# A change to a kernel

A Trainium2 kernel in raw Bass. Each change is traced through the code before it is run; then its result is given, and at the end why.

## The inputs

From the reference program:

~~~python
D_MODEL = 1024
BATCH = 1
SEQ = 256
DEPTH = 2
A_HEADS = 4
A_HEAD_DIM = 128
D_A = A_HEADS * A_HEAD_DIM
CHUNK = 128
B_GROUPS = 4
D_B = D_MODEL - D_A
B_CONV = 3
D_IN_AB = 2 * D_A + 3 * D_B
D_RNN = D_MODEL
LRU_HEADS = 8
LRU_HEAD_DIM = D_RNN // LRU_HEADS
C_CONV = 4
LRU_C = 8.0
N_GROUPS = 4
EXPERTS_PER_GROUP = 8
N_EXPERTS = N_GROUPS * EXPERTS_PER_GROUP
TOP_K = 2
D_EXPERT = 512
MOE_BLOCK = 128
N_EVEN = (DEPTH + 1) // 2
N_ODD = DEPTH // 2
EPS = 1e-6
POOL_WINDOWS = (2, 4, 8, 16)
POOL_GROUPS = len(POOL_WINDOWS)
POOL_GROUP_DIM = D_MODEL // 8
POOL_DIM = POOL_GROUPS * POOL_GROUP_DIM
POOL_WMAX = max(POOL_WINDOWS)
HEAD_DIM = 64
N_Q_HEADS = D_MODEL // 128
N_KV_HEADS = 2
GQA_GROUP = N_Q_HEADS // N_KV_HEADS
ATTN_DIM = N_Q_HEADS * HEAD_DIM
KV_DIM = N_KV_HEADS * HEAD_DIM
WINDOW = 128
BLOCK = 128
ROPE_THETA = 500000.0
ROT_DIM = HEAD_DIM // 4
N_BRANCHES = 2
IN_DIM = POOL_DIM + ATTN_DIM + 2 * KV_DIM + N_BRANCHES * D_MODEL
D_FF = 2816
def setup_inputs(seed=0):
    out = dict(first_inputs(seed))
    for name, value in second_inputs(seed + 1).items():
        if name != "x":
            out[name + "_2"] = value
    return out
def setup_inputs(seed=0):
    import zlib
    import numpy as np
    out = dict(_drawn_inputs(seed))
    spreads = {}
    factors = {'c_b_a': 8.0,
     'c_b_x': 5.849,
     'moe_b_rg': 4.089,
     'q_norm_2': 8.0,
     'k_norm_2': 8.0,
     'sinks_2': 46.118}
    for name, (base, spread) in spreads.items():
        noise = np.random.default_rng([zlib.crc32(name.encode()), seed]).standard_normal(out[name].shape)
        drawn = base * np.exp(spread * noise) if base else spread * noise
        out[name] = __import__('jax').numpy.asarray(drawn.astype(out[name].dtype))
    for name, factor in factors.items():
        out[name] = (out[name] * factor).astype(out[name].dtype)
    return out
~~~

## The kernel

This version passes the check below. Parts that the changes do not touch are left out, as marked.

~~~python
import numpy as np
import concourse.bass as bass
from concourse import mybir
from concourse.alu_op_type import AluOpType as ALU
F32 = mybir.dt.float32
I32 = mybir.dt.int32
BF16 = mybir.dt.bfloat16
F32R = mybir.dt.float32r
ACTF = mybir.ActivationFunctionType
X = mybir.AxisListType.X
P = 128
D = 1024
KD = D // P
T = 256
TT = T // P
# ... lines 16 to 20 left out
D_EXP = 512
# ... lines 22 to 39 left out
EXP_F = KD * D_EXP
WORK_F = 8912
SCRATCH_F = 10080
def constant_table():
# ... lines 44 to 46 left out
    parts.append(("before", (i[:, None] < i[None, :]) * 1.0))
# ... lines 48 to 78 left out
def dense_chunks():
# ... lines 80 to 99 left out
    for l in range(2):
        for s, w in ((f"f1{l}", "w_ffn1"), (f"m{l}", None), (f"f2{l}", "w_ffn2")):
            if w:
# ... lines 103 to 105 left out
                continue
# ... lines 107 to 112 left out
class Signal:
# ... lines 114 to 116 left out
    def up(self, *event):
        self.n += self.step
        self.at[event] = self.n
        return self.sem
    def value(self, event):
        return self.step if self.known is None else self.known[event]
class Waiting:
    def __init__(self, e):
        self.e, self.seen = e, {}
    def wait_ge(self, signal, *event):
        value = signal.value(event)
        if self.seen.get(signal.name, 0) < value:
            self.seen[signal.name] = value
            self.e.wait_ge(signal.sem, value)
def build(nc, a, out, known):
    G, V, S, TE = nc.gpsimd, nc.vector, nc.scalar, nc.tensor
    PE, ACT, DVE, POOL, SP = (Waiting(e) for e in (nc.tensor, nc.scalar, nc.vector, nc.gpsimd, nc.sync))
# ... lines 134 to 139 left out
    products = signal("products")
    rounded = signal("rounded")
    acted = signal("acted")
    remainder = signal("remainder")
    vec = signal("vec")
# ... lines 145 to 168 left out
    xflat, _ = place("xT", KD * T)
    hflat, _ = place("hT", KD * T)
    xT, hT = k_view(xflat, T), k_view(hflat, T)
# ... lines 172 to 174 left out
    both = [place(n, KD)[0] for n in ("gain_both", "gain_squared")]
# ... lines 176 to 198 left out
    ps = nc.alloc_psum_tensor("ps", [P, 8, 512], F32)
    bank = [ps[:, b, :] for b in range(8)]
# ... lines 201 to 244 left out
    U, L = N_HEADS, T + EDGE
# ... lines 246 to 259 left out
    sq = of_tokens(p1)
# ... lines 261 to 265 left out
    squares_of_moe = view(work, EXP_F, KD)
    y_halves = [k_view(place(f"y_{h}", KD * T, F32R, work_at + 4 * j * KD * T)[0], T) for j, h in enumerate(("hi", "lo"))]
    ms = small_q[:, 0:TT * U].rearrange("p (a u) -> p a u", a=TT)
# ... lines 269 to 278 left out
    AS_LOADED = [key for key, _, split in chunks
# ... lines 280 to 291 left out
    STAGES = ["ab", "moe0", "lru", "moe1", "f10", "m0", "f20", "f11", "m1", "f21"]
    LATER = STAGES[4:]
    AS_COLUMNS = ("ab", "m0", "m1")
    ROUTED = {"moe0": 0, "moe1": 1}
    before = dict(zip(STAGES, ["in"] + STAGES))
    GAIN = {"ab": small_of("norm_mix_g", 0, KD), "moe0": small_of("norm_ffn_g", 0, KD),
            "lru": small_of("norm_mix_g", KD, KD), "moe1": small_of("norm_ffn_g", KD, KD)}
    for l in range(2):
        GAIN[f"f1{l}"] = small_of("ln_ffn1_2", l * KD, KD)
        GAIN[f"m{l}"] = small_of("ln_mix_2", l * KD, KD)
        GAIN[f"f2{l}"] = small_of("ln_ffn2_2", l * KD, KD)
    GAIN["f10"] = both[0]
    FINAL = small_of("norm_final_g")
    def after_of(s):
        return STAGES[STAGES.index(s) + 1] if s != STAGES[-1] else None
# ... lines 307 to 311 left out
    def x_event(s, q):
        p = before[s]
# ... lines 314 to 318 left out
    def seq(ins, *event):
        ins.then_inc(vec.up(*event), 1)
        DVE.e.wait_ge(vec.sem, vec.n)
        DVE.seen[vec.name] = vec.n
    def pool_seq(ins, *event):
        ins.then_inc(pooled.up(*event), 1)
# ... lines 325 to 334 left out
    def places(l):
# ... lines 336 to 346 left out
        last, after = {}, []
        for n, where in enumerate(taken):
            after.append(last.get(where))
            last[where] = n
        return taken, after, last
    PLACES = [places(l) for l in range(2)]
    def matrix_event(l, pr, s):
        ring, i = PLACES[l][0][pr * RING + s]
        at = {"a": 0, "b": 3, "x": 6, "w": 9}[ring] + i
        return (expert_ring + extra + further_places)[at], (matrix_loaded + extra_loaded + further_loaded)[at]
    FURTHER = [expert_ring[0:3] + expert_ring[4:6] + [extra[EXTRA[l][1][0] // 2]] for l in range(2)]
    def read_by(l, n):
        pr, s = divmod(n, RING)
        return ("gu", l, pr, s // 2) if s < 4 else ("down", l, pr)
    def last_of(l, *where):
# ... lines 362 to 367 stand in the diff
            if emptied[b]:
                PE.wait_ge(*emptied[b])
            emptied[b] = by
        def keep_awake(n, b):
            if emptied[b]:
                PE.wait_ge(*emptied[b])
            for _ in range(n):
                mm(bank[b], zeros[:, 0:P], zeros[:, :], start=True, stop=True)
        def triple(o, w, x, start, stop, **kw):
            mm(o, w[0], x[0], start=start, stop=False, **kw)
            mm(o, w[0], x[1], start=False, stop=False, **kw)
            return mm(o, w[1], x[0], start=False, stop=stop, **kw)
        def square_mean(s, b):
            claim(b, acted, "rms", s)
# ... lines 382 to 385 left out
                for tt in range(TT):
                    for j in range(2):
                        ins = mm(bank[b][:, T + tt:T + tt + 1], square_sum[:, j * T + tt * P:j * T + (tt + 1) * P],
                                 C("mean")[:, 0:1], start=j == 0, stop=j == 1)
            if s == "f10":
                PE.wait_ge(vec, "final_sum")
                ins = mm(bank[b][:, T:2 * T], C("mean"), final_sum, start=True, stop=True)
            ins.then_inc(products.up("ms", s), 1)
        def tile_products(key, b, ready, x=h_halves, ks=range(KD)):
            w = weights(key)
            for f in range(2):
# ... lines 397 to 403 stand in the diff
            w = weights(key)
            PE.wait_ge(remainder, key, 1)
            for tt in range(TT):
                for k in range(KD):
                    PE.wait_ge(remainder, "h", s, k)
                    ins = triple(bank[b][:, tt * CHUNK:(tt + 1) * CHUNK],
                                 [h[:, k, tt * P:(tt + 1) * P] for h in h_halves],
                                 [v[:, :, k, :] for v in w], k == 0, k == KD - 1)
            ins.then_inc(products.up(key, 1), 1)
        def h_of(s):
            return lambda k: (remainder, "h", s, k)
        def project(s, first, ready, ks=range(KD), x=h_halves):
# ... lines 416 to 422 stand in the diff
                if j and after in ROUTED:
                    logits(after, j - 1)
            if after in ROUTED:
                sums_of_tokens(after, 3)
                logits(after, 3)
        def logits(s, q):
            l, n = ROUTED[s], N_GROUPS + N_EXP
            if q == 0:
                PE.wait_ge(routers_loaded, "routers")
                claim(6, vec, "lg", l)
                claim(7, vec, "lg", l)
            if q == 2:
                sums_of_tokens(s, 2)
            for k in (2 * q, 2 * q + 1):
                PE.wait_ge(vec, "h", s, k)
                for tt in range(TT):
                    ins = mm(bank[6 + tt][:, 0:n], hT[:, k, tt * P:(tt + 1) * P], w_route[l][:, k, :],
                             start=k == 0, stop=k == KD - 1)
            if q == 3:
                ins.then_inc(products.up("route", l), 1)
        def sums_of_tokens(s, q):
            if q == 2:
# ... lines 445 to 459 stand in the diff
            claim(1, acted, "v", 0)
            first_token_products(("ab", 0), 1)
            claim(2, acted, "v", 1)
            token_products(("ab", 1), 2, "ab")
            PE.wait_ge(consts_loaded)
            square_mean("ab", 0)
            out_of = [("us", 0), ("us", 1), ("gc", 0), ("gc", 1), ("gx", 0), ("gx", 1), ("yb", 0), ("yb", 1)]
            for j, b in enumerate((3, 4, 5, 6, 7, 1, 3, 4)):
                claim(b, vec, *out_of[j])
                tile_products(("ab", 2 + j), b, h_of("ab"))
                if j == 1:
                    PE.wait_ge(vec, "ws", NA - 1)
                    claim(2, acted, "wsT")
# ... lines 473 to 475 left out
                if j == 6:
                    PE.wait_ge(vec, "ln", 1)
                    claim(0, vec, "ya", 1)
                    claim(2, vec, "ya", 3)
# ... lines 480 to 485 left out
        def lru():
            wa, wx = (k_view(slot(("lru", n))[:, 0:KD * P], P) for n in ("c_w_a", "c_w_x"))
            def gates(g):
                for m in range(2):
                    claim(2 + m, acted, "tanh", g, m)
# ... lines 491 to 495 left out
            for j, b in enumerate((0, 1, 2, 0)):
                claim(b, vec, "xr_in", j)
                if j:
                    tile_products(("lru", j), b, h_of("lru"))
# ... lines 500 to 505 left out
            for j in range(4):
                if j < 2:
                    gates(j)
                elif j == 2:
                    gates(2)
                    gates(3)
                claim(4 + j, vec, "scaled_gate", j)
                tile_products(("lru", 4 + j), 4 + j, h_of("lru"))
            project("lru", 8, lambda k: (remainder, "gy", k // 2))
        def as_loaded(key, b, ready, x):
            w = k_view(slot(key), CHUNK)
            PE.wait_ge(dense_loaded[place_of[key]], *key)
            for f in range(2):
                for k in range(KD):
                    PE.wait_ge(*ready(k))
# ... lines 521 to 533 left out
        def moe(l):
            s = f"moe{l}"
            for b in range(4):
                claim(1 + b, acted, "h_tok", l, b)
                for j in range(4):
                    i = 4 * b + j
                    ins = TE.transpose(bank[1 + b][:, j * P:(j + 1) * P],
                                       hT[:, i % KD, (i // KD) * P:(i // KD + 1) * P], C("ident"))
                ins.then_inc(products.up("h_tok", s, b), 1)
            PE.wait_ge(vec, "chosen", l)
            claim(7, vec, "ranked", l)
            b7 = bank[7]
            mm(b7[:, 0:N_EXP], C("before"), chosen[:, 0, :], start=True, stop=True)
            mm(b7[:, N_EXP:2 * N_EXP], C("ones"), chosen[:, 0, :], start=True, stop=False)
            mm(b7[:, N_EXP:2 * N_EXP], C("before"), chosen[:, 1, :], start=False, stop=True)
# ... lines 549 to 565 left out
        def gate_up(pr, m, matrix, ks=range(KD)):
            half = D_EXP // 2
            for k in ks:
                for x in range(2):
                    w = k_view(matrix[x], D_EXP)
                    for hf in range(2):
                        c = (2 * x + hf) * CAP
                        ins = mm(bank[2 + pr][c:c + CAP, m * half:(m + 1) * half],
                                 xs[:, k, (2 * pr + x) * CAP:(2 * pr + x + 1) * CAP],
                                 w[:, k, hf * half:(hf + 1) * half], start=k == 0, stop=k == KD - 1)
# ... lines 576 to 595 left out
        def quad(l, qd):
            PE.wait_ge(vec, "pick", l, qd)
            claim(0, acted, "xs", l, qd)
            gather(0).then_inc(products.up("gather", l, qd, 0), 1)
            claim(1, vec, "xs", l, qd)
            gather(1).then_inc(products.up("gather", l, qd, 1), 1)
            PE.wait_ge(acted, "xs", l, qd)
            for pr in range(2):
                claim(2 + pr, vec, "hid", l, qd, pr)
                for m in range(2):
                    if 2 * qd + pr == LAST_PAIR and m == 1:
                        last_up(l, pr)
                        continue
                    matrix = []
                    for x in range(2):
                        where, event = matrix_event(l, 2 * qd + pr, 2 * m + x)
                        PE.wait_ge(event, l, 2 * qd + pr, 2 * m + x)
                        matrix.append(where)
                    if pr + m == 0:
                        for i in range(PARTS):
# ... lines 616 to 620 left out
                            elif qd == 0:
                                ins.then_inc(products.up("gu", l, 0, 0, i), 1)
                        claim(5, acted, "spread", l, qd)
                        PE.wait_ge(vec, "pick_g", l, qd)
                        transposes(5, pick_g).then_inc(products.up("pickT", l, qd), 1)
                        continue
                    gate_up(pr, m, matrix).then_inc(products.up("gu", l, 2 * qd + pr, m), 1)
                PE.wait_ge(vec, "hid", l, qd, pr)
                claim(4, vec, "hidT", l, qd, pr)
                transposes(4, hid[pr]).then_inc(products.up("hidT", l, qd, pr), 1)
                PE.wait_ge(vec, "hidT", l, qd, pr)
                if pr == 0:
                    claim(6, acted, "y", l, qd)
                    claim(7, vec, "y", l, qd)
                if 2 * qd + pr == LAST_PAIR:
                    last_down(l, pr)
                    continue
                matrix = []
                for x in range(2):
                    where, event = matrix_event(l, 2 * qd + pr, 4 + x)
                    PE.wait_ge(event, l, 2 * qd + pr, 4 + x)
# ... lines 642 to 646 left out
            for q, b in enumerate((5, 0, 1, 4)):
                claim(b, vec, "mx", l, qd, q)
# ... lines 649 to 695 left out
        def ffn(s):
            def gate_up_of(g):
                claim(2 * (g % 2), vec, "gate", s, g)
                if (s, "g", g) in AS_LOADED:
                    first_products(s, 2 * (g % 2))
                else:
                    tile_products((s, "g", g), 2 * (g % 2), h_of(s))
                claim(2 * (g % 2) + 1, vec, "up", s, g)
                tile_products((s, "u", g), 2 * (g % 2) + 1, h_of(s))
                if g == 0:
                    square_mean(s, 3)
            def down(g):
# ... lines 708 to 715 left out
                for n, (f, k) in enumerate(steps):
                    PE.wait_ge(remainder, key, f)
                    ins = triple(bank[4 + k // 2][:, (k % 2) * T:(k % 2 + 1) * T], [v[:, f, k, :] for v in w],
# ... lines 719 to 721 left out
                    elif not last and k == KD - 1:
                        ins.then_inc(products.up(key, f), 1)
            gate_up_of(0)
            for q in range(4):
                claim(4 + q, vec, "x", s, q)
# ... lines 727 to 730 left out
        def mix(l):
            s = f"m{l}"
            for j in range(13):
                b = 1 + j if j < 3 else 6 + j % 2
                if j < 3:
                    claim(b, acted, "qkv", s, j)
# ... lines 737 to 739 left out
                else:
                    claim(b, vec, *(("u", s, j) if j < 5 else ("scaled", s, j)))
                    tile_products((s, j), b, h_of(s))
                if j == 7:
                    PE.wait_ge(vec, "rope", s)
                    for tt in range(TT):
                        for j0, j1 in ((0, 4), (4, 5)):
                            bq = 1 + 2 * tt + j0 // 4
                            claim(bq, acted, "qkT", s, tt, j0)
# ... lines 749 to 752 left out
                if j == 8:
                    PE.wait_ge(acted, "qkT", s, 1, 4)
                    for b in range(6):
                        claim(b, vec, "score", s, *((1, b) if b < 4 else (0, b - 4)))
# ... lines 757 to 764 left out
                if j == 11:
# ... lines 766 to 768 left out
                    for b in range(2):
                        claim(b, vec, "poolY", s, 2 * b + 1)
# ... lines 771 to 779 left out
            for b in range(6):
                claim(PT_BANK[b], *((acted if b % 2 == 0 else vec), "pT", s, b))
# ... lines 782 to 791 left out
            claim(2, acted, "oT", s, 0)
            claim(3, acted, "oT", s, 1)
# ... lines 794 to 807 left out
        def branch(s, br, i):
# ... lines 809 to 813 left out
            claim(b, vec, "merge", s, br, i)
# ... lines 815 to 829 left out
        if key in (("ab", 0), ("ab", 1)) or (key[0][0] == "m" and key[1] in (0, 1, 2)):
# ... lines 831 to 834 left out
    def act_program(_):
# ... lines 836 to 839 left out
            probes[0] += 1
            S.activation(probe[:, :], C("eps"), function).then_inc(acted.up("probe", probes[0]), 1)
        def hi(key, halves=(0, 1)):
            ACT.wait_ge(dense_loaded[place_of[key]], *key)
            for f in halves:
                if turn[key] >= 2:
                    ACT.wait_ge(products, *used(halved[turn[key] - 2], f))
                if key[0] in ("lru", "f10"):
                    ACT.wait_ge(products, *last_of(0 if key[0] == "lru" else 1, "b", turn[key] % 2))
                S.copy(half_of(key, f, 0), tile_of(slot(key), key, f)).then_inc(rounded.up(key, f), 1)
# ... lines 850 to 855 stand in the diff
            ACT.wait_ge(*x_event(s, q))
            if s == "lru":
                ACT.wait_ge(products, *last_of(0, "b", 2))
            elif s == "f10":
                ACT.wait_ge(products, *last_of(1, "b", 2))
                ACT.wait_ge(vec, "gain_both")
            elif halves_free[s]:
                ACT.wait_ge(products, *halves_free[s])
            for k in (2 * q, 2 * q + 1):
                S.activation(h_halves[0][:, k, :], xT[:, k, :], ACTF.Copy, scale=GAIN[s][:, k:k + 1]).then_inc(
                    rounded.up("h", s, k), 1)
        def whole(s):
            for k in range(KD):
# ... lines 869 to 871 left out
                S.activation(whole_h[:, k, :], xT[:, k, :], ACTF.Copy, scale=GAIN[s][:, k:k + 1]).then_inc(
                    acted.up("whole", s, k), 1)
        def squares(s):
            if s in hT_free:
                ACT.wait_ge(*hT_free[s])
            elif s != "ab":
                ACT.wait_ge(products, "ms", before[s])
            for q in range(4):
                S.activation(pair(hT, q), pair(xT, q), ACTF.Square).then_inc(acted.up("sq", s, q), 1)
        def rms_later(s, b):
            ACT.wait_ge(products, "ms", s)
            n = T + TT if s in AS_COLUMNS else T
            S.activation(root[:, 0:n], bank[b][:, 0:n], ACTF.Sqrt, bias=C("eps")).then_inc(acted.up("rms", s), 1)
        def ab():
# ... lines 886 to 891 left out
            table(ACTF.Sqrt)
# ... lines 893 to 897 left out
            for j in range(2):
                ACT.wait_ge(products, ("ab", j), 1)
                for tt in range(TT):
                    c = slice(j * CHUNK, (j + 1) * CHUNK)
                    ins = S.activation(v_tok_ab[:, tt, c], bank[1 + j][:, tt * CHUNK:(tt + 1) * CHUNK], ACTF.Gelu_apprx_tanh,
                                       scale=of_token[:, tt:tt + 1], accum_out=ab_stat[:, 2 * tt + j:2 * tt + j + 1])
                ins.then_inc(acted.up("v", j), 1)
            for j in range(2):
                hi(("ab", 4 + j))
                ACT.wait_ge(vec, "us", j)
                S.activation(pair(ab_y, j), pair(ab_y, j), ACTF.Gelu_apprx_tanh).then_inc(acted.up("u", j), 1)
# ... lines 909 to 911 left out
            for tt in range(TT):
                ACT.wait_ge(acted, "v", 1)
                ins = S.activation(ab_cen[:, tt, :], v_tok_ab[:, tt, :], ACTF.Square, bias=ab_stat[:, 4 + tt:5 + tt],
# ... lines 915 to 918 left out
            S.activation(ab_stat[:, 8:10], ab_stat[:, 8:10], ACTF.Sqrt).then_inc(acted.up("std"), 1)
# ... lines 920 to 927 left out
        def project(s, first, ahead):
            after = after_of(s)
            for j in range(4):
                if j:
                    (gained if after in LATER else square_for_tokens)(after, j - 1)
                if j < len(ahead):
                    hi(ahead[j])
            (gained if after in LATER else square_for_tokens)(after, 3)
            if after in LATER:
                squares(after)
        def lru():
# ... lines 939 to 942 left out
            table(ACTF.Sqrt)
# ... lines 944 to 947 left out
            def first_tap(j):
                ACT.wait_ge(vec, "xr_in", j)
                for c in (2 * j, 2 * j + 1):
                    ins = S.activation(lru_xr[:, c, :], lru_pad[:, c, 0:T], ACTF.Identity, bias=small_of("c_conv_b", c, 1),
                                       scale=small_of("c_conv_w", c, 1))
                ins.then_inc(acted.up("tap", j), 1)
            def gates(g):
                for m in range(2):
                    ACT.wait_ge(products, "gate", g, m)
                    ACT.wait_ge(vec, "half_b")
                    for f in range(2):
                        h = 2 * g + f
                        ins = S.activation((lru_ra, lru_bx)[m][:, h, :], bank[2 + m][:, f * T:(f + 1) * T],
                                           ACTF.Tanh, bias=lru_cst[:, 4 + m, h:h + 1], scale=0.5)
                    ins.then_inc(acted.up("tanh", g, m), 1)
                ACT.wait_ge(acted, "tanh", g, 0)
                for h in (2 * g, 2 * g + 1):
                    less = lru_cst[:, 1, h:h + 1]
                    ins = S.activation(hT[:, h, :], lru_ra[:, h, :], ACTF.Tanh, bias=less, scale=less)
                ins.then_inc(acted.up("less", g), 1)
                ACT.wait_ge(acted, "less", g)
                for h in (2 * g, 2 * g + 1):
                    c = lru_cst[:, 0, h:h + 1]
                    ins = S.activation(lru_ra[:, h, :], lru_ra[:, h, :], ACTF.Exp, bias=c, scale=c)
# ... lines 972 to 974 left out
                S.activation(pair(lru_xr, g), pair(lru_ra, g), ACTF.Square).then_inc(acted.up("ra_squared", g), 1)
# ... lines 976 to 987 left out
            for g in range(4):
                ACT.wait_ge(vec, "factor", g)
                S.activation(pair(hT, g), pair(hT, g), ACTF.Sqrt).then_inc(acted.up("root", g), 1)
            for j in range(4):
                ACT.wait_ge(vec, "scaled_gate", j)
                S.activation(pair(lru_gate, j), pair(lru_gate, j), ACTF.Gelu_apprx_tanh).then_inc(acted.up("gelu", j), 1)
# ... lines 994 to 998 left out
        def moe(l):
            s = f"moe{l}"
            for tt in range(TT):
                ACT.wait_ge(products, "ms", s, tt)
                S.activation(root[:, T + tt:T + tt + 1], bank[5 * tt][:, 0:1], ACTF.Sqrt, bias=C("eps")).then_inc(
# ... lines 1004 to 1006 left out
            for b in range(4):
                S.activation(h_tok[:, 4 * b * P:4 * (b + 1) * P], bank[1 + b], ACTF.Copy,
                             scale=of_token[:, b // 2:b // 2 + 1]).then_inc(acted.up("h_tok", l, b), 1)
            table(ACTF.Exp)
            g = lg[:, :, 0:N_GROUPS]
            ACT.wait_ge(vec, "shifted", l)
            S.activation(g, g, ACTF.Exp).then_inc(acted.up("exp_g", l), 1)
            ACT.wait_ge(vec, "second", l)
            S.activation(gmx[:, :, 4:5], gmx[:, :, 4:5], ACTF.Exp).then_inc(acted.up("exp_e", l), 1)
            if l == 0:
                ACT.wait_ge(vec, "lam")
                S.activation(lru_cst[:, 1, :], lru_cst[:, 2, :], ACTF.Exp).then_inc(acted.up("lam"), 1)
# ... lines 1019 to 1025 left out
        def silu_of(pr):
            return S.activation(silu_g[pr], bank[2 + pr][:, 0:D_EXP // 2], ACTF.Silu)
# ... lines 1028 to 1064 left out
        def ffn(s):
# ... lines 1066 to 1072 left out
            def silu(n):
                ACT.wait_ge(vec, "gate", s, n)
                S.activation(silu_f[n % 2], silu_f[n % 2], ACTF.Silu).then_inc(acted.up("silu", s, n), 1)
# ... lines 1076 to 1096 left out
            if s != "f21":
                after = STAGES[STAGES.index(s) + 1]
                hi((after, 0) if after[0] == "m" else (after, "g", 0))
                for q in range(4):
                    gained(after, q)
                squares(after)
        def rms_final():
            ACT.wait_ge(vec, "mean_of")
            S.activation(mean_of, mean_of, ACTF.Sqrt, bias=C("eps")).then_inc(acted.up("rms_final"), 1)
        def exps(s, blk):
            nm, sk, sm = stat[:, 0:8], stat[:, 16:24], stat[:, 24:32]
            ACT.wait_ge(vec, "max", s, blk)
            for h in range(N_Q):
                S.activation(prob[blk][:, h, :], prob[blk][:, h, :], ACTF.Exp, bias=nm[:, h:h + 1],
                             accum_out=sm[:, h:h + 1])
            S.activation(sk, sk, ACTF.Exp).then_inc(acted.up("exp", s, blk), 1)
        def heads_of(s, j):
            ACT.wait_ge(products, (s, j), 1)
            for tt in range(TT):
                src = bank[1 + j][:, tt * CHUNK:(tt + 1) * CHUNK]
                if j < 2:
                    dst = qk[:, tt, 0:N_Q, :].rearrange("p (i g) c -> p i g c", g=2)[:, :, j, :]
                    ins = S.activation(dst, src.rearrange("p (i c) -> p i c", i=4), ACTF.Copy, scale=of_token[:, tt:tt + 1])
                else:
                    S.activation(qk[:, tt, N_Q:U, :].rearrange("p u c -> p (u c)"), src[:, 0:P], ACTF.Copy,
                                 scale=of_token[:, tt:tt + 1])
                    ins = S.activation(v_tok[:, tt, :], src[:, P:2 * P], ACTF.Copy, scale=of_token[:, tt:tt + 1])
            ins.then_inc(acted.up("qkv", s, j), 1)
        def mix(l):
            s = f"m{l}"
            hi((s, 1))
            for j in range(13):
# ... lines 1129 to 1138 left out
                if j >= 5:
                    c = 2 * (j - 5)
                    ACT.wait_ge(vec, "scaled", s, j)
                    S.activation(sig[:, c:c + 2, :], sig[:, c:c + 2, :], ACTF.Tanh, scale=0.5).then_inc(acted.up("sig", s, j), 1)
                if j == 3:
                    ACT.wait_ge(acted, "qkv", s, 2)
                    S.activation(sq.rearrange("p a u c -> p (a u) c"), qk.rearrange("p a u c -> p (a u) c"),
                                 ACTF.Square).then_inc(acted.up("qk_sq", s), 1)
                    mf = ms.rearrange("p a u -> p (a u)")
                    ACT.wait_ge(vec, "qk_ms", s)
                    S.activation(mf, mf, ACTF.Sqrt).then_inc(acted.up("qk_rms", s), 1)
# ... lines 1150 to 1180 left out
    def dve_program(_):
        def lo(key, halves=(0, 1)):
# ... lines 1183 to 1186 left out
        def lo_pair(event, halves, src, q):
            DVE.wait_ge(rounded, *event)
            V.tensor_tensor(pair(halves[1], q), pair(src, q), pair(halves[0], q).bitcast(F32),
                            ALU.subtract).then_inc(remainder.up(*event), 1)
        def less(s, q):
            for k in (2 * q, 2 * q + 1):
                DVE.wait_ge(rounded, "h", s, k)
                DVE.wait_ge(*x_event(s, q))
                V.scalar_tensor_tensor(h_halves[1][:, k, :], xT[:, k, :], GAIN[s][:, k:k + 1], h_halves[0][:, k, :].bitcast(F32),
                                       ALU.mult, ALU.subtract).then_inc(remainder.up("h", s, k), 1)
        def sum_squares(s):
            DVE.wait_ge(acted, "sq", s, 1)
            if s not in ("ab", "lru", "f10"):
                DVE.wait_ge(products, "ms", before[s])
            seq(V.tensor_tensor(square_sum, hflat[:, 0:2 * T], hflat[:, 2 * T:4 * T], ALU.add))
            for q in (2, 3):
                DVE.wait_ge(acted, "sq", s, q)
                seq(V.tensor_tensor(square_sum, square_sum, hflat[:, 2 * q * T:2 * (q + 1) * T], ALU.add),
                    *(("ss", s) if q == 3 else ()))
        def reciprocal_later(s):
            DVE.wait_ge(acted, "rms", s)
            n = T + TT if s in AS_COLUMNS else T
            seq(V.reciprocal(root_inverse[:, 0:n], root[:, 0:n]), "rinv", s)
        def add_to_x(s, q, b, scale):
            if s == "f10":
# ... lines 1212 to 1221 stand in the diff
                    less(after_of(s), j)
                else:
                    for k in (2 * j, 2 * j + 1):
                        DVE.wait_ge(vec, "x", s, j)
                        V.tensor_scalar(hT[:, k, :], xT[:, k, :], GAIN[after_of(s)][:, k:k + 1], None, ALU.mult).then_inc(
                            vec.up("h", after_of(s), k), 1)
        def entry():
            V.memset(zeros[:, :], 0.0).then_inc(vec.up("zeros"), 1)
            DVE.wait_ge(small_loaded)
            V.tensor_tensor(both[0], FINAL, small_of("ln_ffn1_2", 0, KD), ALU.mult).then_inc(vec.up("gain_both"), 1)
            V.tensor_tensor(both[1], FINAL, FINAL, ALU.mult).then_inc(vec.up("gain_squared"), 1)
            lambdas()
        def ab():
# ... lines 1235 to 1248 left out
            for j, b in enumerate((3, 4)):
# ... lines 1250 to 1252 left out
                if j == 0:
                    DVE.wait_ge(acted, "v", 1)
                    parts = ab_stat[:, 0:4].rearrange("p (a j) -> p a j", j=2)
                    seq(V.tensor_tensor(less_mean, parts[:, :, 0], parts[:, :, 1], ALU.add))
                    seq(V.tensor_scalar(less_mean, less_mean, -1.0 / D_A, None, ALU.mult), "less_mean")
            for j, b in enumerate((5, 6)):
                DVE.wait_ge(products, ("ab", 4 + j), 1)
                seq(V.tensor_tensor(pair(ab_acc, j), two(bank[b]), over_tiles(rinv_squared), ALU.mult), "gc", j)
                if j == 0:
                    DVE.wait_ge(acted, "var")
                    seq(V.tensor_scalar(std, ab_stat[:, 6:8], 1.0 / D_A, EPS, ALU.mult, ALU.add), "var")
# ... lines 1264 to 1266 left out
            for tt in range(TT):
                v = v_tok_ab[:, tt, :]
                V.tensor_scalar(v, v, less_mean[:, tt:tt + 1], less_std[:, tt:tt + 1], ALU.add, ALU.mult).then_inc(
                    vec.up("ln", tt), 1)
            for j, b in enumerate((7, 1)):
                DVE.wait_ge(products, ("ab", 6 + j), 1)
                seq(V.tensor_tensor(ab_gx[:, 2 * j:2 * j + 2, PAD_B:], two(bank[b]), pair(ab_acc, j), ALU.mult), "gx", j)
                for c in (2 * j, 2 * j + 1):
                    seq(V.tensor_scalar(ab_acc[:, c, :], ab_gx[:, c, 0:T], small_of("b_conv_w", c, 1), None, ALU.mult))
                    for tap in (1, 2):
                        seq(V.scalar_tensor_tensor(ab_acc[:, c, :], ab_gx[:, c, tap:tap + T],
                                                   small_of("b_conv_w", tap * NA + c, 1), ab_acc[:, c, :], ALU.mult, ALU.add))
# ... lines 1279 to 1287 left out
            for h in range(NA):
                m = bank[h // 2 * 2][:, (h % 2) * T:(h % 2 + 1) * T].rearrange("p (c t) -> p c t", c=TT)
                bias = small_of("a_ws_b", h * P, P).unsqueeze(1).to_broadcast([P, TT, P])
                seq(V.scalar_tensor_tensor(mixed[:, h, :].rearrange("p (c t) -> p c t", c=TT), m, small_of("a_ln_g", h, 1), bias,
                                           ALU.mult, ALU.add))
# ... lines 1293 to 1303 left out
        def decay():
# ... lines 1305 to 1307 left out
            seq(V.tensor_scalar(s, y, 2.0, None, ALU.add))
# ... lines 1309 to 1312 left out
            seq(V.tensor_scalar(pol, s2, 1.0 / (2 * terms + 1), 1.0 / (2 * terms - 1), ALU.mult, ALU.add))
            for n in range(terms - 2, -1, -1):
                seq(V.tensor_tensor(pol, pol, s2, ALU.mult))
                seq(V.tensor_scalar(pol, pol, 1.0 / (2 * n + 1), None, ALU.add))
            seq(V.tensor_tensor(pol, pol, s, ALU.mult))
            seq(V.tensor_scalar(s, lam, 0.0, None, ALU.min))
            seq(V.scalar_tensor_tensor(pol, pol, -2.0, s, ALU.mult, ALU.add))
# ... lines 1320 to 1323 left out
        def lru():
# ... lines 1325 to 1336 left out
            def convolve(j):
                DVE.wait_ge(acted, "tap", j)
                for tap in (1, 2, 3):
                    for c in (2 * j, 2 * j + 1):
                        if tap > 1:
                            DVE.wait_ge(vec, "conv", tap - 1, c)
                        V.scalar_tensor_tensor(lru_xr[:, c, :], lru_pad[:, c, tap:tap + T], small_of("c_conv_w", tap * KD + c, 1),
                                               lru_xr[:, c, :], ALU.mult, ALU.add).then_inc(
                                                   vec.up(*(("xr", c) if tap == 3 else ("conv", tap, c))), 1)
            def factors(g):
                DVE.wait_ge(acted, "tanh", g, 1)
                DVE.wait_ge(vec, "xr", 2 * g + 1)
                V.scalar_tensor_tensor(pair(lru_bx, g), pair(lru_bx, g), 1.0, pair(lru_xr, g), ALU.add, ALU.mult).then_inc(
                    vec.up("input", g), 1)
            def more_factors(g):
                DVE.wait_ge(acted, "ra_squared", g)
                V.scalar_tensor_tensor(pair(hT, g), pair(lru_xr, g), 1.0, pair(hT, g), ALU.add, ALU.mult).then_inc(
# ... lines 1354 to 1381 left out
            for g in range(4):
                DVE.wait_ge(acted, "root", g)
                DVE.wait_ge(vec, "input", g)
                seq(V.tensor_tensor(pair(lru_bx, g), pair(lru_bx, g), pair(hT, g), ALU.mult), "bx", g)
                for h in (2 * g, 2 * g + 1):
                    ins = V.tensor_tensor_scan(lru_xr[:, h, :], lru_ra[:, h, :], lru_bx[:, h, :], 0.0, ALU.mult, ALU.add)
# ... lines 1388 to 1405 left out
        def route(l):
# ... lines 1407 to 1411 left out
            for tt in range(TT):
                ins = V.scalar_tensor_tensor(lg[:, tt, :], bank[6 + tt][:, 0:n], of_token[:, tt:tt + 1],
                                             small_of("moe_b", l * n, n), ALU.mult, ALU.add)
# ... lines 1415 to 1417 left out
            seq(V.tensor_scalar(tmp_e.rearrange("p a (g j) -> p a g j", g=N_GROUPS), in_g, -2.0 * NEG, NEG, ALU.mult, ALU.add))
# ... lines 1419 to 1421 left out
            seq(V.scalar_tensor_tensor(ev, one1, 2 * NEG, ev, ALU.mult, ALU.add))
            first_max(tmp_e, ev, C("rank_e"), N_EXP, col_of[4], col_of[1])
            seq(V.tensor_tensor(chosen, one1, tmp_e, ALU.add), "chosen", l)
# ... lines 1425 to 1428 left out
            seq(V.scalar_tensor_tensor(posm, k_view(bank[7][:, 0:TT * N_EXP], N_EXP), 1.0, chosen, ALU.add, ALU.mult))
        def weigh(l):
            DVE.wait_ge(acted, "exp_g", l)
            seq(V.tensor_reduce(col_of[2], lg[:, :, 0:N_GROUPS], X, ALU.add))
            seq(V.reciprocal(col_of[2], col_of[2]))
            DVE.wait_ge(acted, "exp_e", l)
            seq(V.tensor_scalar(col_of[5], col_of[4], 1.0, None, ALU.add))
# ... lines 1436 to 1440 left out
            seq(V.tensor_tensor(gates, gates, tmp_e, ALU.add))
# ... lines 1442 to 1466 left out
        def add_quad(b, q):
            xsl = xflat[:, q * 2 * T:(q + 1) * 2 * T]
            return V.tensor_tensor(xsl, bank[b], xsl, ALU.add)
# ... lines 1470 to 1513 left out
        def places_back(l, tag, passes):
            shift = again_done[l, tag][4]
            V.tensor_scalar(posm, posm, float(passes * CAP), None, ALU.add).then_inc(shift, 1)
            V.wait_ge(shift, passes + 1)
        def further(l, tag, passes):
            fp, fa, fv, _, shift = again_done[l, tag]
            with V.Fori(0, passes) as p:
                V.tensor_scalar(posm, posm, -float(CAP), None, ALU.add).then_inc(shift, 1)
# ... lines 1522 to 1544 left out
        def final_squares():
            DVE.wait_ge(vec, "gain_squared")
            for k in range(KD):
                DVE.wait_ge(acted, "sq", "f10", k // 2)
                g = both[1][:, k:k + 1]
                if k:
                    ins = V.scalar_tensor_tensor(final_sum, hT[:, k, :], g, final_sum, ALU.mult, ALU.add)
                else:
                    ins = V.tensor_scalar(final_sum, hT[:, k, :], g, None, ALU.mult)
# ... lines 1554 to 1563 left out
        def x_final():
            for k in range(KD):
                V.scalar_tensor_tensor(xT[:, k, :], xT[:, k, :], FINAL[:, k:k + 1], rinv_final, ALU.mult, ALU.mult).then_inc(
                    vec.up("x_final", k), 1)
        def ffn(s):
# ... lines 1569 to 1617 left out
            if s != "f21":
                after = STAGES[STAGES.index(s) + 1]
                lo((after, 0) if after[0] == "m" else (after, "g", 0))
            for q in range(4):
                DVE.wait_ge(products, key, "q", q)
                add_to_x(s, q, 4 + q, 0.5)
                if s != "f21" and q:
                    less(after, q - 1)
            if s != "f21":
                less(after, 3)
        def head_norm(s):
            l = int(s[1])
            qf, sf = qk.rearrange("p a u c -> p (a u) c"), sq.rearrange("p a u c -> p (a u) c")
            mf = ms.rearrange("p a u -> p (a u)")
            DVE.wait_ge(acted, "qk_sq", s)
            seq(V.tensor_reduce(mf, sf, X, ALU.add))
            seq(V.tensor_scalar(mf, mf, 1.0 / HD, EPS, ALU.mult, ALU.add), "qk_ms", s)
# ... lines 1635 to 1651 left out
            for tt in range(TT):
                V.tensor_tensor(x1[:, tt], rt[0][:, tt], rt[1][:, tt], ALU.subtract)
                ins = V.tensor_tensor(x2[:, tt], rt[2][:, tt], rt[3][:, tt], ALU.add)
            ins.then_inc(vec.up("rope", s), 1)
            yield
        def softmax(s, blk):
# ... lines 1658 to 1663 left out
            for q in range(8 // nh):
                ins = V.scalar_tensor_tensor(
                    pb[:, q * nh:(q + 1) * nh, :], bank[q if blk else 4 + q].rearrange("p (h k) -> p h k", h=nh), HD ** -0.5,
                    band.unsqueeze(1).to_broadcast([P, nh, w]), ALU.mult, ALU.add)
# ... lines 1668 to 1677 left out
            seq(V.tensor_tensor(sm, sm, sk, ALU.add))
            seq(V.reciprocal(sm, sm))
            seq(V.tensor_tensor(pb, pb, sm.unsqueeze(2).to_broadcast([P, N_Q, w]), ALU.mult), "prob", s, blk)
        def merge(s, br, i):
# ... lines 1682 to 1685 left out
            seq(V.scalar_tensor_tensor(dst, sig[:, br * 8 + k0:br * 8 + k0 + 2, :], 1.0, two(bank[b]), ALU.add, ALU.mult),
                "merge", s, br, i)
            if br == 1:
                m = merged[:, k0:k0 + 2, :]
                V.tensor_tensor(m, m, dst, ALU.add).then_inc(vec.up("merged", s, i), 1)
                lo_pair(("merged", s, i), y_halves, merged, i)
        def mix(l):
# ... lines 1693 to 1695 left out
            for j in range(13):
# ... lines 1697 to 1704 left out
                elif 3 <= j < 5:
# ... lines 1706 to 1710 left out
                elif j >= 5:
# ... lines 1712 to 1719 left out
                elif 8 <= j < 11:
                    next(past, None)
                elif j == 11:
# ... lines 1723 to 1751 left out
    def pool_program(_):
        def pools(s):
# ... lines 1754 to 1761 left out
            for n, w in enumerate(WINDOWS):
                sh = w // 2
                pool_seq(G.tensor_tensor(dst[:, n:, EDGE:L], src[:, n:, EDGE:L], src[:, n:, EDGE - sh:L - sh], ALU.add))
# ... lines 1765 to 1770 left out
        def first_sums(s):
            q = [work[:, EXP_F + i * 2 * T:EXP_F + (i + 1) * 2 * T] for i in range(3)]
            POOL.wait_ge(acted, "sq", s, 1)
            pool_seq(G.tensor_tensor(square_sum, q[0], q[1], ALU.add))
            POOL.wait_ge(acted, "sq", s, 2)
            pool_seq(G.tensor_tensor(square_sum, square_sum, q[2], ALU.add), "ss", s)
        for s in ROUTED:
# ... lines 1778 to 1781 left out
    def sp_program(_):
# ... lines 1783 to 1785 left out
        def dense_load(n):
            key = order[n]
            if n >= RING:
# ... lines 1789 to 1791 left out
                elif old in AS_LOADED:
                    SP.wait_ge(products, old, 1)
                elif old[0] == "lru":
                    SP.wait_ge(products, "gate", 3, 1)
                elif old[1] == "pool_w":
# ... lines 1797 to 1806 left out
        def matrix(l, pr, s):
            dst, event = matrix_event(l, pr, s)
            sync.dma_start(dst, matrix_source(l, pr, s)).then_inc(event.up(l, pr, s), 16)
        def piece(l, n, i, parts, said_by=None):
            pr, s = divmod(n, RING)
            dst, event = matrix_event(l, pr, s)
            c = slice(i * EXP_F // parts, (i + 1) * EXP_F // parts)
            said = said_by.up(l) if said_by else event.up(l, pr, s, *(() if i == parts - 1 else (i,)))
            sync.dma_start(dst[:, c], matrix_source(l, pr, s)[:, c]).then_inc(said, 16)
        def experts(l, first, last):
            for n in range(first, last):
# ... lines 1818 to 1823 left out
                elif n == N_MATRIX - 4:
# ... lines 1825 to 1829 left out
                elif n == N_MATRIX - 2:
# ... lines 1831 to 1835 left out
                elif old != 1 and n not in (N_MATRIX - 3, N_MATRIX - 1):
# ... lines 1837 to 1839 left out
        def next_chunks(l, first, last):
            for n in range(first, last):
# ... lines 1842 to 1884 left out
        for l in range(2):
# ... lines 1886 to 1890 left out
            for i, both in enumerate(EXTRA[l]):
                for d in both:
                    old = [k for k in order[:last] if place_of[k] == d][-1]
                    SP.wait_ge(products if old in AS_LOADED else remainder, old, 1)
# ... lines 1895 to 1973 left out
~~~

## The check

Each version is built for the chip and then run in the instruction-level simulator with its race detector on. The run must end, and the outputs must be finite and agree with the reference within bounds. A version can fail by a data race, a semaphore race, a deadlock, NaN or inf, wrong values, a read of memory that it has not written, or a refusal by the build. The simulator fills memory that was never written with NaN and refuses most reads of bytes that still belong to an earlier tile.

## Change 1, to the kernel above

~~~diff
--- before.py
+++ after.py
@@ -362,6 +362,7 @@
         return read_by(l, PLACES[l][2][where])
     PT_BANK = (0, 1, 4, 5, 6, 7)
     BRANCH_BANK = ((2, 3, 0, 1), (4, 5, 6, 7))
+    LAST_BANK = (4, 2)
     def pe_program(_):
         emptied = [()] * 8
         def claim(b, *by):
@@ -397,7 +398,7 @@
                 PE.wait_ge(remainder, key, f)
                 for n, k in enumerate(ks):
                     PE.wait_ge(*ready(k))
-                    ins = triple(bank[b][:, f * T:(f + 1) * T], [v[:, f, k, :] for v in w],
+                    ins = triple(bank[b[f] if isinstance(b, tuple) else b][:, f * T:(f + 1) * T], [v[:, f, k, :] for v in w],
                                  [v[:, k, :] for v in x], n == 0, n == KD - 1)
                 ins.then_inc(products.up(key, f), 1)
         def token_products(key, b, s):
@@ -416,7 +417,10 @@
             after = after_of(s)
             for j in range(4):
                 claim(1 + j, vec, "x", s, j)
-                if (s, first + j) in AS_LOADED:
+                if j == 3 and after in ROUTED:
+                    claim(LAST_BANK[1], vec, "x", s, j)
+                    tile_products((s, first + j), LAST_BANK, ready, x, ks=ks)
+                elif (s, first + j) in AS_LOADED:
                     as_loaded((s, first + j), 1 + j, lambda k: (vec, "gy", k // 2), lru_gate)
                 else:
                     tile_products((s, first + j), 1 + j, ready, x, ks=ks)
@@ -445,15 +449,15 @@
                 for tt in range(TT):
                     claim(5 * tt, acted, "rms", s, tt)
                 PE.wait_ge(pooled, "ss", s)
-            else:
-                PE.wait_ge(acted, "sq", s, 3)
             x = k_view(square_sum, T) if q == 2 else pair(squares_of_moe, 3)
-            for tt in range(TT):
-                for j in range(2):
+            for j in range(2):
+                if q == 3:
+                    PE.wait_ge(acted, "sq", s, 3, *(() if j else ("half",)))
+                for tt in range(TT):
                     ins = mm(bank[5 * tt][:, 0:1], x[:, j, tt * P:(tt + 1) * P], C("mean")[:, 0:1],
                              start=q == 2 and j == 0, stop=q == 3 and j == 1)
-                if q == 3:
-                    ins.then_inc(products.up("ms", s, tt), 1)
+                    if q == 3 and j == 1:
+                        ins.then_inc(products.up("ms", s, tt), 1)
         def ab():
             PE.wait_ge(vec, "zeros")
             keep_awake(16, 7)
@@ -850,6 +854,12 @@
         def square_for_tokens(s, q):
             if q == 0:
                 table(ACTF.Sqrt)
+            if q == 3:
+                for f in range(2):
+                    ACT.wait_ge(vec, "x", before[s], 3, *(() if f else ("half",)))
+                    S.activation(squares_of_moe[:, KD - 2 + f, :], xT[:, KD - 2 + f, :], ACTF.Square).then_inc(
+                        acted.up("sq", s, 3, *(() if f else ("half",))), 1)
+                return
             ACT.wait_ge(*x_event(s, q))
             S.activation(pair(squares_of_moe, q), pair(xT, q), ACTF.Square).then_inc(acted.up("sq", s, q), 1)
         def gained(s, q):
@@ -1212,10 +1222,22 @@
                 DVE.wait_ge(vec, "x_final", 2 * q + 1)
             xs_ = xflat[:, q * 2 * T:(q + 1) * 2 * T]
             V.scalar_tensor_tensor(xs_, bank[b], scale, xs_, ALU.mult, ALU.add).then_inc(vec.up("x", s, q), 1)
+        def last_pair_to_x(s, key, scale):
+            for f in range(2):
+                k, event = KD - 2 + f, ("x", s, 3, *(() if f else ("half",)))
+                DVE.wait_ge(products, key, f)
+                V.scalar_tensor_tensor(xT[:, k, :], bank[LAST_BANK[f]][:, f * T:(f + 1) * T], scale, xT[:, k, :], ALU.mult, ALU.add).then_inc(
+                    vec.up(*event), 1)
+                DVE.wait_ge(vec, *event)
+                V.tensor_scalar(hT[:, k, :], xT[:, k, :], GAIN[after_of(s)][:, k:k + 1], None, ALU.mult).then_inc(
+                    vec.up("h", after_of(s), k), 1)
         def project(s, first, ahead, scale):
             for j in range(4):
                 if j < len(ahead):
                     lo(ahead[j])
+                if j == 3 and after_of(s) in ROUTED:
+                    last_pair_to_x(s, (s, first + j), scale)
+                    continue
                 DVE.wait_ge(products, (s, first + j), 1)
                 add_to_x(s, j, 1 + j, scale)
                 if after_of(s) in LATER:
~~~

### Trace

1. Hunks in diff order.
 - `LAST_BANK = (4, 2)` is a new name in `build`.
 - `tile_products` accepts a pair of banks, one per half `f`.
 - PE `project`: for j = 3 before a routed stage, a second claim (bank 2), and the tuple passed to `tile_products`, ahead of the `AS_LOADED` test.
 - `sums_of_tokens`: the loops over `j` and `tt` are swapped, and the `sq` wait is split into "half" and full.
 - ACT `square_for_tokens`: q = 3 becomes two activations on tiles 6 and 7.
 - DVE: a new `last_pair_to_x`, called for j = 3 in `project`, replaces one add and two gain products.

2. Which stages take the new path? `STAGES` puts moe0 after ab and moe1 after lru, and `ROUTED` holds those two. The PE test is `after in ROUTED`, the DVE test is `after_of(s) in ROUTED`, and ACT reaches `square_for_tokens` only when `after` is not in `LATER`. All three select ab and lru, so the engines agree. `LAST_BANK` is a local of `build`, visible in both inner programs.

3. Bank use at j = 3. The claims by j are banks 1, 2, 3, 4. At j = 3 `claim(1 + j, ...)` takes bank 4, then `claim(LAST_BANK[1], vec, "x", s, j)` takes bank 2. Bank 2 was last claimed at j = 1 under ("x", s, 1), so the wait is for DVE's add of chunk 1, which reads `bank[2]`. That add needs only `products` of chunk first+1, long since issued. In fact `logits(after, 1)` at j = 2 waits for `vec, "h", s, 2`, which DVE raises after that add. No cycle arises here.

4. The writes. f = 0 goes to `bank[4][:, 0:256]`, f = 1 to `bank[2][:, 256:512]`. Each half has its own start at n == 0 and stop at n == 7. The Trainium skill's PSUM page says a first matmul clears the written bits of its whole bank; each bank now holds one group, so nothing else is cleared. DVE reads `bank[LAST_BANK[f]][:, f * T:(f + 1) * T]`: the same banks and columns.

5. Does DVE read a bank while PE writes it? DVE waits `products, key, 0`, raised on the last matmul of f = 0; PE then writes bank 2 while DVE reads bank 4. The same PSUM page makes two engines in one bank and quadrant a collision, and different banks clean. Bank 2 is read after `products, key, 1`. Between those, PE touches banks 6 and 7 (logits) and 0 and 5 (sums). The next users of 2 and 4 are `claim(1 + b, ...)` in `moe` with b = 1 and b = 3. Both find ("x", s, 3), now the increment of f = 1, the second read. Bank 4's read is earlier in DVE's count, and reaching that value needs its increment too. The reuse is covered.

6. Event names. DVE raises ("x", s, 3, "half") then ("x", s, 3). ACT waits on `"x", before[s], 3` with "half" for f = 0; `before["moe0"]` is "ab" and `before["moe1"]` is "lru". ACT raises ("sq", s, 3, "half") then ("sq", s, 3); PE waits for "half" at j = 0 and for the full one at j = 1. Every waited name has one producer.

7. Counts on `vec`. Let the half be v: add of tile 6 gives v, gain product of tile 6 v+1, add of tile 7 v+2, gain product of tile 7 v+3. DVE waits v before reading `xT[:, 6]` and v+2 before reading `xT[:, 7]`, so both same-engine reads after writes are closed by a semaphore, as the VectorE page asks. Could v+1 be met by the tile 7 add ahead of the tile 6 product? One DVE queue raises both, and the PSUM page calls that queue strict FIFO; the replaced code also issued its two products with no wait between.

8. Data hazards. `xT[:, 6, :]` is read by ACT and DVE after v, and DVE then writes only tile 7: disjoint. `hT[:, 6]` is written before the f = 1 products end, which is earlier than before. PE's products read `h_halves` or the passed `x`, and pairs 0 to 2 of `hT` were already written in the same loop while later chunks ran. In lru, `hT` last held factors read by DVE's own "bx" step, earlier in its queue, with `seq` waiting for it.

9. Can ACT's earlier write to `squares_of_moe[:, 6, :]` hit something PE still reads in f = 1? That view starts at float 4096 of `work` and its tile 6 lies at 5632 to 5887. `y_halves` fill floats 0 to 4095. Pairs 0 to 2 of the same view were already written during chunks 1 to 3, whose matmuls read every k of the operand. The placement of the lru buffers is left out; no printed operand covers those bytes.

10. Swapped sums. q = 2: j = 0 starts bank 0 (tt = 0) and bank 5 (tt = 1); j = 1 adds to each. q = 3: j = 0 adds tile 6 after the half wait, j = 1 adds tile 7, stops and raises ("ms", s, tt). Two groups are open at once, but in banks 0 and 5, so neither start clears the other. ACT reads bank 0 after ms 0 while PE writes bank 5. The q = 2 claims and the wait on `pooled, "ss"` remain.

11. The `AS_LOADED` order. If ("lru", 11) were loaded unsplit, the new branch would ask `remainder` for an event that may not exist. The list's contents are left out; nothing printed puts the last chunk there, so this stays an open risk only.

12. Waiting order. PE at j = 3 issues products, then `logits(after, 2)`, `sums_of_tokens(after, 3)`, `logits(after, 3)`. ACT's half needs DVE's half, which needs products f = 0, already issued. DVE's `lo(ahead[j])` still precedes the last pair and depends on ACT's `hi`, issued before the q = 3 squares. No loop forms.

13. Operands: DVE takes one PSUM input and one SBUF input at partition 0; fp32 throughout; ACT squares SBUF to SBUF. All legal.

14. Nothing found fails. The riskiest access is PE's f = 1 write into bank 2, closed by the claim waiting for ("x", s, 1) and by the re-registered ("x", s, 3). The remaining doubt is the unseen `AS_LOADED`. The forecast is a pass.

Verdict before the run: it passes the check (chance of passing: 86 in 100).

### Result

The version passed the check. It also gave the right result on a Trainium2 chip.

## Why change 1 passed

A near version failed with a data race:

~~~text
PsumBankConflict: PSUM bank conflict (core 0): DVE READ(ps) and the earlier PE WRITE(ps) both use PSUM bank 4, partitions 0-31, and nothing orders them: the earlier instruction is PE instruction #677 and engine DVE is only synchronized with PE instructions through #658.
Prior Instruction I-818 :  PE Matmult out=[dt.float32@ps_set+2304:[[4096, 128], [1, 256]]] in=[dt.float32r@h_hi_70_set+1536:[[2048, 128], [1, 256]], dt.float32r@w_hi0_66_set+1792:[[2048, 128], [1, 128]]] start_tensor_calc=False stop_tensor_calc=False tile_size=(128, 128) tile_position=(0, 0) 
[cut]
~~~

From that version to this one:

~~~diff
--- before.py
+++ after.py
@@ -363,4 +363,5 @@
     PT_BANK = (0, 1, 4, 5, 6, 7)
     BRANCH_BANK = ((2, 3, 0, 1), (4, 5, 6, 7))
+    LAST_BANK = (4, 2)
     def pe_program(_):
         emptied = [()] * 8
@@ -398,5 +399,5 @@
                 for n, k in enumerate(ks):
                     PE.wait_ge(*ready(k))
-                    ins = triple(bank[b][:, f * T:(f + 1) * T], [v[:, f, k, :] for v in w],
+                    ins = triple(bank[b[f] if isinstance(b, tuple) else b][:, f * T:(f + 1) * T], [v[:, f, k, :] for v in w],
                                  [v[:, k, :] for v in x], n == 0, n == KD - 1)
                 ins.then_inc(products.up(key, f), 1)
@@ -417,5 +418,8 @@
             for j in range(4):
                 claim(1 + j, vec, "x", s, j)
-                if (s, first + j) in AS_LOADED:
+                if j == 3 and after in ROUTED:
+                    claim(LAST_BANK[1], vec, "x", s, j)
+                    tile_products((s, first + j), LAST_BANK, ready, x, ks=ks)
+                elif (s, first + j) in AS_LOADED:
                     as_loaded((s, first + j), 1 + j, lambda k: (vec, "gy", k // 2), lru_gate)
                 else:
@@ -1223,5 +1227,5 @@
                 k, event = KD - 2 + f, ("x", s, 3, *(() if f else ("half",)))
                 DVE.wait_ge(products, key, f)
-                V.scalar_tensor_tensor(xT[:, k, :], bank[4][:, f * T:(f + 1) * T], scale, xT[:, k, :], ALU.mult, ALU.add).then_inc(
+                V.scalar_tensor_tensor(xT[:, k, :], bank[LAST_BANK[f]][:, f * T:(f + 1) * T], scale, xT[:, k, :], ALU.mult, ALU.add).then_inc(
                     vec.up(*event), 1)
                 DVE.wait_ge(vec, *event)
~~~

The easiest place to break is DVE's early read of the last pair. `last_pair_to_x` waits only for `products, key, 0` before reading the half 0 columns, while PE goes straight on to f = 1 of the same chunk. The near version put both halves in bank 4.

Its message names that pair. The PE write at `ps_set+2304` is 4 × 512 + 256, so bank 4, columns 256 to 511. The weight offset 1792 is 1024 + 6 × 128 and the moving offset 1536 is 6 × 256, so this is f = 1, k = 6. DVE was ordered through #658. Eighteen matmuls cover k = 0 to 5, so #677 is the 19th after it, which makes #658 likely the last matmul of f = 0. Disjoint columns do not help: the rule, from the PSUM page and the message, goes by bank and 32-partition quadrant.

`LAST_BANK = (4, 2)` sends f = 1 to bank 2, and DVE reads `bank[LAST_BANK[f]]`, so the early read and the continuing writes are in different banks. Bank 2 is free because `claim(LAST_BANK[1], vec, "x", s, j)` first waits for chunk 1's add and then registers ("x", s, 3), the later of the two reads, for the claims in `moe`.

The trace in hindsight. The forecast was right. Step 5 decided it: PE writes bank 2 while DVE reads bank 4. That is the pair the near version had in one bank. Step 3 closed the borrowing of bank 2. Step 14 ranks the bank 2 write as riskiest, although the near run broke on the bank 4 read; step 5 had already closed that.

Step 11 rested on the left-out contents of `AS_LOADED`, and step 9 on the left-out lru placement. The simulator pass settles both for this version: the `remainder` events for the last chunk exist, and no race arises on `squares_of_moe`. The correct chip result is a separate reported fact.

To carry over. When a consumer is let in after the first half of a PSUM product, check that the half still being written lies in another bank, not just other columns, and that the borrowed bank is claimed for its old reader and re-registered for its new one.
